# A change to a kernel

A Trainium2 kernel in Tile. Each change is traced through the code before it is run; then its result is given, and at the end why.

## The reference

~~~python
import jax, jax.numpy as jnp
from jax import lax
import numpy as np
D_MODEL = 1024
BATCH = 1
SEQ = 2048
DEPTH = 1
HEAD_DIM = 64
N_HEADS_FOX = D_MODEL // (2 * HEAD_DIM)
N_HEADS_SB = D_MODEL // (2 * HEAD_DIM)
D_FOX = N_HEADS_FOX * HEAD_DIM
D_SB = N_HEADS_SB * HEAD_DIM
D_MIX = D_FOX + D_SB
N_IN = 3 * D_FOX + 3 * D_SB + N_HEADS_FOX
BLOCK_Q = 128
D_FF = int(round(8 * D_MODEL / 3 / 64)) * 64
CONV_WIDTH = 3
N_MOD = 6
EPS = 1e-6
kernel_name = 'hybrid_fox_stickbreaking_convffn_adaln'
def rms_norm(x, g):
    xf = x.astype(jnp.float32)
    y = xf * lax.rsqrt(jnp.mean(xf * xf, axis=-1, keepdims=True) + EPS)
    return (y * g.astype(jnp.float32)).astype(x.dtype)
def split_heads(t, n_heads):
    B, S, _ = t.shape
    return t.reshape(B, S, n_heads, HEAD_DIM).transpose(0, 2, 1, 3)
def head_rms_norm(o, g):
    B, H, S, Dh = o.shape
    o = o.transpose(0, 2, 1, 3)
    return rms_norm(o, g.reshape(H, Dh)).reshape(B, S, H * Dh)
def to_blocks(t):
    B, H, S = t.shape[:3]
    nb = S // BLOCK_Q
    t = t.reshape((B, H, nb, BLOCK_Q) + t.shape[3:])
    return jnp.moveaxis(t, 2, 0)
def from_blocks(t):
    nb, B, H, bq, Dh = t.shape
    return jnp.moveaxis(t, 0, 2).reshape(B, H, nb * bq, Dh)
def forgetting_attention(q, k, v, log_f):
    S = q.shape[2]
    scale = HEAD_DIM ** -0.5
    F = jnp.cumsum(log_f.astype(jnp.float32), axis=-1)
    kpos = jnp.arange(S)
    nb = S // BLOCK_Q
    def one_block(args):
        i, q_blk, F_blk = args
        qpos = i * BLOCK_Q + jnp.arange(BLOCK_Q)
        s = jnp.einsum('bhqd,bhkd->bhqk', q_blk, k, preferred_element_type=jnp.float32) * scale
        s = s + F_blk[..., None] - F[:, :, None, :]
        causal = kpos[None, :] <= qpos[:, None]
        s = jnp.where(causal, s, -jnp.inf)
        p = jax.nn.softmax(s, axis=-1)
        return jnp.einsum('bhqk,bhkd->bhqd', p.astype(v.dtype), v)
    out = lax.map(one_block, (jnp.arange(nb), to_blocks(q), to_blocks(F)))
    return from_blocks(out)
def stick_breaking_attention(q, k, v):
    S = q.shape[2]
    scale = HEAD_DIM ** -0.5
    kpos = jnp.arange(S)
    nb = S // BLOCK_Q
    def one_block(args):
        i, q_blk = args
        qpos = i * BLOCK_Q + jnp.arange(BLOCK_Q)
        z = jnp.einsum('bhqd,bhkd->bhqk', q_blk, k, preferred_element_type=jnp.float32) * scale
        strict = kpos[None, :] < qpos[:, None]
        log_one_minus_beta = jnp.where(strict, jax.nn.log_sigmoid(-z), 0.0)
        rest = lax.cumsum(log_one_minus_beta, axis=3, reverse=True) - log_one_minus_beta
        log_a = jax.nn.log_sigmoid(z) + rest
        a = jnp.where(strict, jnp.exp(log_a), 0.0)
        return jnp.einsum('bhqk,bhkd->bhqd', a.astype(v.dtype), v)
    out = lax.map(one_block, (jnp.arange(nb), to_blocks(q)))
    return from_blocks(out)
def causal_depthwise_conv(u, w, b):
    C = u.shape[-1]
    y = lax.conv_general_dilated(
        u, w.astype(u.dtype).reshape(CONV_WIDTH, 1, C),
        window_strides=(1,), padding=[(CONV_WIDTH - 1, 0)],
        dimension_numbers=('NWC', 'WIO', 'NWC'), feature_group_count=C)
    return y + b.astype(u.dtype)
def setup_inputs(seed: int = 0) -> dict:
    key = jax.random.key(seed)
    ks = jax.random.split(key, 16)
    L, D = DEPTH, D_MODEL
    f32 = jnp.float32
    def nrm(k, shape, s):
        return jax.random.normal(k, shape, f32) * s
    return {
        'x': nrm(ks[0], (BATCH, SEQ, D), 1.0),
        'c': nrm(ks[1], (BATCH, D), 1.0),
        'w_ada': nrm(ks[2], (L, D, N_MOD * D), D ** -0.5),
        'b_ada': nrm(ks[3], (L, N_MOD * D), 0.02),
        'g_attn': 1.0 + nrm(ks[4], (L, D), 0.02),
        'w_in': nrm(ks[5], (L, D, N_IN), D ** -0.5),
        'b_fgate': 2.0 + nrm(ks[6], (L, N_HEADS_FOX), 0.5),
        'g_out_fox': 1.0 + nrm(ks[7], (L, D_FOX), 0.02),
        'g_out_sb': 1.0 + nrm(ks[8], (L, D_SB), 0.02),
        'w_out': nrm(ks[9], (L, D_MIX, D), D_MIX ** -0.5),
        'g_mlp': 1.0 + nrm(ks[10], (L, D), 0.02),
        'w_up': nrm(ks[11], (L, D, 2 * D_FF), D ** -0.5),
        'conv_w': nrm(ks[12], (L, CONV_WIDTH, 2 * D_FF), CONV_WIDTH ** -0.5),
        'conv_b': nrm(ks[13], (L, 2 * D_FF), 0.02),
        'w_down': nrm(ks[14], (L, D_FF, D), D_FF ** -0.5),
        'g_final': 1.0 + nrm(ks[15], (D,), 0.02),
    }
def reference(x, c, w_ada, b_ada, g_attn, w_in, b_fgate, g_out_fox, g_out_sb, w_out,
              g_mlp, w_up, conv_w, conv_b, w_down, g_final):
    sizes = [D_FOX, D_FOX, D_FOX, D_SB, D_SB, D_SB]
    offsets = np.cumsum(sizes).tolist()
    for l in range(DEPTH):
        mod = jax.nn.silu(c) @ w_ada[l] + b_ada[l]
        shift_a, scale_a, gate_a, shift_m, scale_m, gate_m = [
            m[:, None, :] for m in jnp.split(mod, N_MOD, axis=-1)]
        h = rms_norm(x, g_attn[l]) * (1.0 + scale_a) + shift_a
        proj = h @ w_in[l]
        q_f, k_f, v_f, q_s, k_s, v_s, f_logit = jnp.split(proj, offsets, axis=-1)
        log_f = jax.nn.log_sigmoid((f_logit + b_fgate[l]).astype(jnp.float32))
        o_fox = forgetting_attention(split_heads(q_f, N_HEADS_FOX), split_heads(k_f, N_HEADS_FOX),
                                     split_heads(v_f, N_HEADS_FOX), log_f.transpose(0, 2, 1))
        o_sb = stick_breaking_attention(split_heads(q_s, N_HEADS_SB), split_heads(k_s, N_HEADS_SB),
                                        split_heads(v_s, N_HEADS_SB))
        mix = jnp.concatenate([head_rms_norm(o_fox, g_out_fox[l]),
                               head_rms_norm(o_sb, g_out_sb[l])], axis=-1)
        x = x + gate_a * (mix @ w_out[l])
        h = rms_norm(x, g_mlp[l]) * (1.0 + scale_m) + shift_m
        u = causal_depthwise_conv(h @ w_up[l], conv_w[l], conv_b[l])
        u_gate, u_val = jnp.split(u, 2, axis=-1)
        x = x + gate_m * ((jax.nn.silu(u_gate) * u_val) @ w_down[l])
    return rms_norm(x, g_final)
_drawn_inputs = setup_inputs
def setup_inputs(seed=0):
    import zlib
    import numpy as np
    out = dict(_drawn_inputs(seed))
    spreads = {}
    factors = {'g_attn': 4.805,
     'g_out_fox': 7.924,
     'g_out_sb': 7.462,
     'g_mlp': 4.529,
     'conv_b': 5.551,
     'g_final': 2.85}
    for name, (base, spread) in spreads.items():
        noise = np.random.default_rng([zlib.crc32(name.encode()), seed]).standard_normal(out[name].shape)
        drawn = base * np.exp(spread * noise) if base else spread * noise
        out[name] = __import__('jax').numpy.asarray(drawn.astype(out[name].dtype))
    for name, factor in factors.items():
        out[name] = (out[name] * factor).astype(out[name].dtype)
    return out
~~~

## The kernel

This version passes the check below. Parts that the changes do not touch are left out, as marked.

~~~python
from contextlib import ExitStack
import concourse.bass as bass
import concourse.tile as tile
from concourse import mybir
from concourse._compat import with_exitstack
from concourse.masks import make_identity
F32 = mybir.dt.float32
F32R = mybir.dt.float32r
BF16 = mybir.dt.bfloat16
AF = mybir.ActivationFunctionType
ALU = mybir.AluOpType
PSUM = bass.MemoryType.PSUM
DRAM = bass.MemoryType.DRAM
P = 128
S = 2048
D = 1024
KT = D // P
HD = 64
NH = 8
NPAIR = 8
TB = 512
NTB = S // TB
DFF = 2752
NFULL = DFF // P
REST = DFF - NFULL * P
EPS = 1e-6
BIG = 1e30
@with_exitstack
def kernel_body(ctx: ExitStack, tc: tile.TileContext, x, c, w_ada, b_ada, g_attn, w_in, b_fgate,
                      g_out_fox, g_out_sb, w_out, g_mlp, w_up, conv_w, conv_b, w_down, g_final, out):
    nc = tc.nc
    x, out = x[0], out[0]
    w_ada, w_in, w_out, w_up, conv_w, w_down = w_ada[0], w_in[0], w_out[0], w_up[0], conv_w[0], w_down[0]
    def f(t):
        return t.bitcast(F32)
    def split(hi, lo, src, lo_engine=None):
        nc.scalar.activation(hi, src, AF.Copy)
        (lo_engine or nc.gpsimd).tensor_sub(lo, src, f(hi))
    const = ctx.enter_context(tc.tile_pool(name="const", bufs=1))
    dram = ctx.enter_context(tc.tile_pool(name="dram", bufs=1, space=DRAM))
    hs = [[dram.tile([P, 2, TB], F32, name=f"hs{t}_{k}") for k in range(KT)] for t in range(NTB)]
    os_ = [[dram.tile([P, TB], F32, name=f"os{p}_{t}") for t in range(NTB)] for p in range(NPAIR)]
    h2s = [dram.tile([P, 2, 2 * TB], F32, name=f"h2s{k}") for k in range(KT)]
    wos = [dram.tile([P, 2, D], F32, name=f"wos{k}") for k in range(KT)]
    x1s = [dram.tile([P, D], F32, name=f"x1s{t}") for t in range(S // P)]
    zs = [dram.tile([NH, TB], F32, name=f"zs{t}") for t in range(NTB)]
    fs = dram.tile([NH, S], F32, name="fs")
    rstd = [dram.tile([2 * NPAIR, TB], F32, name=f"rstd{t}") for t in range(NTB)]
    gate_m = dram.tile([P, D], F32, name="gate_m")
    ident = const.tile([P, P], F32, name="ident")
    make_identity(nc, ident)
    identb = const.tile([P, P], BF16, name="identb")
    make_identity(nc, identb)
    ones = const.tile([P, P], F32, name="ones")
    nc.vector.memset(ones, 1.0)
    masks = {}
    for kind, base in (("sb", -1), ("fox", 0)):
        m = masks[kind] = const.tile([P, P], BF16, name=f"mask_{kind}")
        nc.vector.memset(m, 0.0)
        nc.gpsimd.affine_select(out=m, in_=m, pattern=[[-1, P]], base=base, channel_multiplier=1,
                                compare_op=ALU.is_ge, fill=BIG)
    headsel = const.tile([P, 2], F32, name="headsel")
    nc.vector.memset(headsel, 0.0)
    nc.vector.memset(headsel[0:HD, 0:1], 1.0)
    nc.vector.memset(headsel[HD:P, 1:2], 1.0)
    var = [const.tile([P, 4, 2 * NPAIR], F32, name=f"var{t}") for t in range(NTB)]
    epsc = const.tile([P, 1], F32, name="epsc")
    nc.vector.memset(epsc, EPS)
    cols = const.tile([P, P], F32, name="cols")
    conv = const.tile([P, 4, 2 * NFULL + 1], F32, name="conv")
    cs = const.tile([P, KT], F32, name="cs")
    mod_a = const.tile([P, 2, KT], F32, name="mod_a")
    mod_m = const.tile([P, 2, KT], F32, name="mod_m")
    wf = [const.tile([P, KT, NH], F32R, name=f"wf{i}") for i in range(2)]
    bf_c = const.tile([NH, 1], F32, name="bf_c")
    R_C, R_GA, R_GM, R_GF, R_GS, R_BA = 0, 8, 16, 24, 28, 32
    def rms_scale(pool, xts, tag):
        n = len(xts)
        ss = pool.tile([P, n], F32, name=f"ss_{tag}", bufs=4)
        junk = pool.tile([P, D], BF16, name=f"junk_{tag}", bufs=1)
        for i, xt in enumerate(xts):
            nc.scalar.activation(junk, xt, AF.Square, accum_out=ss[:, i:i + 1])
        nc.scalar.activation(ss, ss, AF.Sqrt, bias=epsc, scale=1.0 / D)
        nc.vector.reciprocal(ss, ss)
        return ss
    def modulate(pool, pst, xts, mod, dest, done, tag, lo_engine=None, affine_dve=False):
        r = rms_scale(pool, xts, tag)
        n = len(xts) * P
        for i, xt in enumerate(xts):
            nc.vector.tensor_scalar_mul(xt, xt, r[:, i:i + 1])
        yield
        hs_ = []
        for kt in range(KT):
            ps = pst()
            for i, xt in enumerate(xts):
                nc.tensor.transpose(ps[:, i * P:(i + 1) * P], xt[:, kt * P:(kt + 1) * P], ident)
            hf = pool.tile([P, n], F32, name=f"hf_{tag}", bufs=2)
            if affine_dve:
                nc.vector.tensor_scalar(hf, ps[:, :n], mod[:, 0, kt:kt + 1], mod[:, 1, kt:kt + 1], ALU.mult, ALU.add)
            else:
                nc.scalar.activation(hf, ps[:, :n], AF.Identity, scale=mod[:, 0, kt:kt + 1], bias=mod[:, 1, kt:kt + 1])
            h = dest(kt)
            split(h[:, 0], h[:, 1], hf, lo_engine)
            hs_.append(h)
            if kt:
                done(kt - 1, hs_[kt - 1])
            yield
        done(KT - 1, hs_[-1])
        yield
    def drain(g):
        for _ in g:
            pass
    def interleave(main, n, fillers):
        live = [[g, k, 0] for g, k in fillers if g is not None]
        for i, _ in enumerate(main):
            tick()
            for e in live:
                while e[2] < (i + 1) * e[1] / n:
                    e[2] += 1
                    if next(e[0], StopIteration) is StopIteration:
                        e[2] = 1 << 30
        for e in live:
            while e[2] < e[1] and next(e[0], StopIteration) is not StopIteration:
                e[2] += 1
    pools = {}
    def open_pool(name, side=None, space=None):
        st = pools[name] = ExitStack()
        kw = dict(space=space) if space is not None else {}
        return st.enter_context(tc.tile_pool(name=name, bufs=1, side=side, reuse_waits="tile", **kw))
    def close_pool(*names):
        for name in names:
            pools.pop(name).close()
    psb = open_pool("psb", space=PSUM)
    psa = open_pool("psa", side="right", space=PSUM)
    sl_ = open_pool("sl")
    sb = open_pool("sb", side="right")
    px = open_pool("px", side="right")
    sm = open_pool("mod", side="right")
    def bank(pool, tag, bufs):
        return pool.tile([P, 512], F32, name=f"ps_{tag}", tag=tag, bufs=bufs)
    pj = lambda: bank(psa, "pj", 2)
    qk = lambda: bank(psb, "qk", 2)
    pt = lambda: bank(psb, "pt", 3)
    pv = lambda: bank(psb, "pv", 1)
    def load_x(tb):
        xts = [px.tile([P, D], F32, name="xt", tag="xt", bufs=4) for _ in range(TB // P)]
        for i, xt in enumerate(xts):
            nc.sync.dma_start(xt, x[tb * TB + i * P:tb * TB + (i + 1) * P, :])
        return xts
    def h_tile():
        return sl_.tile([P, 2, TB], F32R, name="hp", bufs=10)
    def wide():
        return f(h_tile()).rearrange("p a n -> p (a n)")
    NR = R_BA + 6 * KT
    rows = sm.tile([NR, P], F32, name="rows")
# ... lines 156 to 158 left out
    b = pv()
    nc.tensor.transpose(b[:, :NR], rows, ident[:NR, :NR])
    nc.vector.tensor_copy(cols[:, :NR], b[:, :NR])
    nc.scalar.activation(cs, cols[:, R_C:R_C + KT], AF.Silu)
    acc = [pj(), pj(), qk(), qk()]
    wsum0 = sm.tile([P, D], F32, name="wsum0")
    for kt in range(KT):
        w = [wide() if kt < 5 else sm.tile([P, D], F32, name="wa", bufs=6) for _ in range(2)]
        for i in range(2):
            nc.sync.dma_start(w[i], w_ada[kt * P:(kt + 1) * P, i * D:(i + 1) * D])
        for g in range(2):
            nc.tensor.matmul(acc[g][0:1, :], cs[:, kt:kt + 1], w[0][:, g * 512:(g + 1) * 512],
                             start=kt == 0, stop=kt == KT - 1)
        if kt == 0:
            nc.vector.tensor_scalar_mul(wsum0, w[1], cs[:, 0:1])
        else:
            nc.vector.scalar_tensor_tensor(wsum0, w[1], cs[:, kt:kt + 1], wsum0, ALU.mult, ALU.add)
    for g in range(2):
        nc.tensor.matmul(acc[2 + g][0:1, :], ones[:, 0:1], wsum0[:, g * 512:(g + 1) * 512], start=True, stop=True)
    xt0 = load_x(0)
    row = sm.tile([1, 2 * D], F32, name="row")
    for g in range(4):
        if g % 2:
            nc.vector.tensor_copy(row[:, g * 512:(g + 1) * 512], acc[g][0:1, :])
        else:
            nc.scalar.activation(row[:, g * 512:(g + 1) * 512], acc[g][0:1, :], AF.Copy)
    row16 = sm.tile([2 * KT, P], F32, name="row16")
    nc.sync.dma_start(row16, row)
    b = pv()
    nc.tensor.transpose(b[:, :2 * KT], row16, ident[:2 * KT, :2 * KT])
    nc.vector.tensor_add(mod_a[:, 1], b[:, 0:KT], cols[:, R_BA:R_BA + KT])
    nc.vector.tensor_add(mod_a[:, 0], b[:, KT:2 * KT], cols[:, R_BA + KT:R_BA + 2 * KT])
    nc.vector.scalar_tensor_tensor(mod_a[:, 0], mod_a[:, 0], 1.0, cols[:, R_GA:R_GA + KT], ALU.add, ALU.mult)
    wfr = sm.tile([P, KT, NH], F32, name="wfr")
    nc.sync.dma_start(wfr, w_in[:, 6 * 512:6 * 512 + NH].rearrange("(k p) n -> p k n", p=P))
    split(wf[0], wf[1], wfr)
    nc.sync.dma_start(bf_c, b_fgate.rearrange("o n -> n o"))
    close_pool("mod")
    sx = open_pool("sx", side="right")
    def forget_sums():
        carry = 0.0
        for t in range(NTB):
            z = px.tile([NH, TB], F32, name="fz", tag="hf_a", bufs=2)
            e = px.tile([NH, TB], F32, name="fe", tag="z", bufs=2)
            nc.sync.dma_start(z, zs[t])
            nc.scalar.activation(e, z, AF.Abs)
            nc.scalar.activation(e, e, AF.Exp, scale=-1.0)
            nc.scalar.activation(e, e, AF.Ln, bias=1.0)
            nc.vector.scalar_tensor_tensor(e, z, 0.0, e, ALU.min, ALU.subtract)
            nc.vector.tensor_tensor_scan(z, e, e, carry, ALU.add, ALU.bypass)
            carry = px.tile([NH, 1], F32, name="carry", bufs=2)
            nc.vector.tensor_copy(carry, z[:, TB - 1:TB])
            nc.sync.dma_start(fs[:, t * TB:(t + 1) * TB], z)
    def load_w(kind, p):
        base = (0 if kind == "fox" else 3 * 512) + p * P
        tiles = []
        for kt in range(KT):
            raw = sl_.tile([P, 3, P], F32, name="wraw", bufs=2)
            nc.sync.dma_start(raw, w_in[kt * P:(kt + 1) * P, base:base + 1024 + P].rearrange(
                "p (a n) -> p a n", n=P)[:, 0:9:4, :])
            w = sl_.tile([P, 2, 3, P], F32R, name="w", bufs=8)
            split(w[:, 0], w[:, 1], raw, nc.vector if kind == "sb" else None)
            tiles.append(w)
        return tiles
    def accumulate(acc, n, w, h, kt):
        for i, (a, bb) in enumerate(((0, 0), (0, 1), (1, 0))):
            nc.tensor.matmul(acc, w[kt][:, a, n], h[:, bb], start=kt == 0 and i == 0, stop=kt == KT - 1 and i == 2)
    def finish_proj(aq, ak, w, hts, res):
        Q = sb.tile([P, 2, 2, TB], F32R, name="Q", bufs=2)
        K = sb.tile([P, 2, TB], F32R, name="K", bufs=5)
        V = sb.tile([P, 4, 2, P], F32R, name="V", bufs=5)
        q2 = sl_.tile([P, 2, TB], F32R, name="q2", bufs=2)
        k2 = sl_.tile([P, 2, TB], F32R, name="q2", bufs=2)
        nc.scalar.activation(q2[:, 0], aq, AF.Copy, scale=-HD ** -0.5)
        nc.vector.scalar_tensor_tensor(q2[:, 1], aq, -HD ** -0.5, f(q2[:, 0]), ALU.mult, ALU.subtract)
        for h in range(2):
            for r in range(2):
                nc.sync.dma_start(f(Q[r * HD:(r + 1) * HD, h]), f(q2[h * HD:(h + 1) * HD]))
        split(k2[:, 0], k2[:, 1], ak, nc.vector)
        for h in range(2):
            for r in range(2):
                nc.sync.dma_start(f(K[r * HD:(r + 1) * HD, h]), f(k2[h * HD:(h + 1) * HD, r]))
        yield
        av = pj()
        for kt in range(KT):
            accumulate(av, 2, w, hts[kt], kt)
            if kt % 2:
                yield
        vT = sl_.tile([P, TB], F32, name="vT", tag="f512", bufs=2)
        nc.scalar.activation(vT, av, AF.Copy)
        b = pt()
        for t in range(4):
            nc.tensor.transpose(b[:, t * P:(t + 1) * P], vT[:, t * P:(t + 1) * P], ident)
        bv = b.rearrange("p (t h d) -> p t h d", t=4, h=2)
        split(V[:, :, :, 0:HD], V[:, :, :, HD:P], bv, nc.vector)
        res.append((Q, K, V))
        yield
    def proj(tb, w, res):
        hts = []
        aq, ak = pj(), pj()
        for kt in range(KT):
            h = h_tile()
            nc.sync.dma_start(f(h), hs[tb][kt])
            hts.append(h)
            accumulate(aq, 0, w, h, kt)
            accumulate(ak, 1, w, h, kt)
            yield
        yield from finish_proj(aq, ak, w, hts, res)
    def norm_proj(tb, xts, w, res):
        aq, ak = pj(), pj()
        z = px.tile([NH, TB], F32, name="z", bufs=2)
        hts = []
        def done(kt, h):
            hts.append(h)
            nc.sync.dma_start(hs[tb][kt], f(h))
            b = pt()
            for i, (a, bb) in enumerate(((0, 0), (0, 1), (1, 0))):
                nc.tensor.matmul(b[0:NH], wf[a][:, kt], h[:, bb], start=i == 0, stop=i == 2)
            if kt == 0:
                nc.vector.tensor_scalar_add(z, b[0:NH], bf_c)
            else:
                nc.vector.tensor_add(z, b[0:NH], z)
            accumulate(aq, 0, w, h, kt)
            accumulate(ak, 1, w, h, kt)
        yield from modulate(px, pt, xts, mod_a, lambda kt: h_tile(), done, "a", nc.vector if tb == 0 else None, tb > 0)
        nc.sync.dma_start(zs[tb], z)
        yield from finish_proj(aq, ak, w, hts, res)
        if tb == NTB - 1:
            forget_sums()
    def logits(kind, cw, need, qcols, hl, Q, K, last):
        b = qk()
        nc.tensor.matmul(b[:, :cw], Q[:, hl, 0, qcols], K[:, hl, :cw], start=True, stop=False)
        nc.tensor.matmul(b[:, :cw], Q[:, hl, 1, qcols], K[:, hl, :cw], start=False, stop=not last)
        if last:
            nc.tensor.matmul(b[:, need - P:need], identb, masks[kind], start=False, stop=True)
        return b
    def weighted(o, kts, blk, V, hl, first, last, diag, dve_hi=False):
        b = pt()
        at = sb.tile([P, 2, 2 * 2 * P], F32R, name="at", bufs=3)
        order = [(1, 0), (0, 0), (0, 1), (1, 1)]
        for i, (kk, qi) in enumerate(order):
            if not (diag and i == 0):
                nc.tensor.transpose(b[:, i * P:(i + 1) * P], blk(kts[kk], qi), ident)
# ... lines 302 to 309 left out
        for kk, kt in enumerate(kts):
            for w in range(2):
                rhs = at[:, w].rearrange("p (s q) -> p s q", q=P)[:, 0:4:3, :] if kk else at[:, w, P:3 * P]
                nc.tensor.matmul(o[:, 0:2 * P], V[kt // 4][:, kt % 4, hl, :], rhs,
                                 start=first and kk == 0 and w == 0, stop=last and kk == 1 and w == 1)
    def sb_head(j, qc, hl, Q, K, V, o):
        n = (2 * j + 2 + 3) // 4
        right = [None, None]
        for ch in range(n - 1, -1, -1):
            at = []
            for qi in range(2):
                need = min(512, (2 * j + qi + 1) * P - ch * 512)
                b = logits("sb", max(need, 2 * P), need, slice((qc + qi) * P, (qc + qi + 1) * P), hl, Q, K[ch],
                           ch == n - 1)
                r = sx.tile([P, 512 + 1], F32, name="r", bufs=8)
                a = sx.tile([P, 512], F32, name="a", bufs=8)
                nc.scalar.activation(r[:, :need], b[:, :need], AF.Sigmoid)
                nc.scalar.activation(a[:, :need], b[:, :need], AF.Sigmoid, scale=-1.0)
                if right[qi] is None:
                    nc.gpsimd.memset(r[:, need:need + 1], 1.0)
                else:
                    nc.gpsimd.tensor_copy(r[:, need:need + 1], right[qi][:, 0:1])
                rev = r[:, 0:need + 1][:, ::-1]
                nc.vector.tensor_tensor_scan(rev, rev, rev, 1.0, ALU.mult, ALU.bypass)
                (nc.vector if (ch + qi) % 3 == 0 else nc.gpsimd).tensor_mul(a[:, :need], a[:, :need], r[:, 1:need + 1])
                right[qi] = r
                at.append(a)
            yield
            nk = min(4, 2 * j + 2 - 4 * ch)
            for m in range(0, nk, 2):
# ... lines 340 to 343 left out
    def fox_head(j, qc, hl, Q, K, V, o, Fb, ls):
        n = (2 * j + 2 + 3) // 4
        rows_ = []
        for qi in range(2):
            W = (2 * j + qi + 1) * P
            a = sx.tile([P, S], F32, name="p", bufs=4)
            mn = None
            for ch in range(n):
# ... lines 352 to 355 left out
                m2 = sx.tile([P, 1], F32, name="mn", bufs=8)
# ... lines 357 to 368 left out
    def tick(n=1):
        for d in deferred:
            d[1] -= n
        while deferred and deferred[0][1] <= 0:
            deferred.pop(0)[0]()
    def attend(kind, p, tb, res, Fbs):
        Q = res[tb][0]
        K = [r[1] for r in res]
        V = [r[2] for r in res]
        oT = sb.tile([P, TB], F32, name="oT", bufs=2)
        if kind == "fox":
            ls = sx.tile([P, 2, 4], F32, name="ls", bufs=2)
        mp = p if kind == "fox" else p + 4
        def head_var(j2):
            sq = sx.tile([P, 2 * P], F32, name="sq", bufs=2)
            cols_ = slice(j2 * 2 * P, (j2 + 1) * 2 * P)
            nc.gpsimd.tensor_mul(sq, oT[:, cols_], oT[:, cols_])
            def reduce():
                b = pt()
                for t in range(2):
                    nc.tensor.matmul(b[:, 2 * t:2 * t + 2], sq[:, t * P:(t + 1) * P], headsel, start=True, stop=True)
                v = var[tb][:, 2 * j2:2 * j2 + 2, 2 * mp:2 * mp + 2]
                bv = b[:, 0:4].rearrange("p (t h) -> p t h", t=2)
                if kind == "fox":
                    l = ls[:, :, 2 * j2:2 * j2 + 2]
                    nc.vector.scalar_tensor_tensor(l, l, EPS, l, ALU.mult, ALU.mult)
                    nc.vector.scalar_tensor_tensor(v, bv, 1.0 / HD, l.rearrange("p h t -> p t h"), ALU.mult, ALU.add)
                else:
                    nc.vector.tensor_scalar(v, bv, 1.0 / HD, EPS, ALU.mult, ALU.add)
            deferred.append([reduce, 10])
        for j2 in range(2):
            j = 2 * tb + j2
            for hl in range(2):
                o = pv()
                if kind == "sb":
                    yield from sb_head(j, 2 * j2, hl, Q, K, V, o)
                else:
                    yield from fox_head(j, 2 * j2, hl, Q, K, V, o, Fbs[hl], ls)
                o2 = sb.tile([HD, 2 * P], F32, name="o2", bufs=2)
                nc.scalar.activation(o2, o[HD:P, 0:2 * P], AF.Copy)
                nc.vector.tensor_add(oT[hl * HD:(hl + 1) * HD, j2 * 2 * P:(j2 + 1) * 2 * P], o[0:HD, 0:2 * P], o2)
            head_var(j2)
        nc.sync.dma_start(os_[mp][tb], oT)
        yield
    def fold_out(gt):
        for kt in range(KT):
            raw = wide()
            nc.sync.dma_start(raw, w_out[kt * P:(kt + 1) * P, :])
            nc.vector.scalar_tensor_tensor(raw, raw, cols[:, R_GF + kt:R_GF + kt + 1], gt, ALU.mult, ALU.mult)
            for n in range(2):
                w = h_tile()
                split(w[:, 0], w[:, 1], raw[:, n * TB:(n + 1) * TB])
                nc.sync.dma_start(wos[kt][:, :, n * TB:(n + 1) * TB], f(w))
                yield
    def late_mod():
# ... lines 424 to 433 left out
        for k in range(4):
            nc.tensor.transpose(b[:, k * P:k * P + 2 * NFULL + 1], cr[:, k], ident[:2 * NFULL + 1, :2 * NFULL + 1])
        nc.vector.tensor_copy(conv, b.rearrange("p (k n) -> p k n", k=4)[:, :, 0:2 * NFULL + 1])
        yield
        late = ((2, 0), (5, 1), (3, None), (4, None))
        for part, gate in late:
            wsum = wide()
            for kt in range(KT):
                w = wide()
                nc.sync.dma_start(w, w_ada[kt * P:(kt + 1) * P, part * D:(part + 1) * D])
                if kt == 0:
                    nc.gpsimd.tensor_scalar_mul(wsum, w, cs[:, 0:1])
                else:
                    nc.gpsimd.tensor_scalar_mul(w, w, cs[:, kt:kt + 1])
                    nc.gpsimd.tensor_add(wsum, wsum, w)
                yield
            if gate is not None:
                gt = wide()
                nc.sync.dma_start(gt, b_ada[0:1, part * D:(part + 1) * D].to_broadcast([P, D]))
                for n in range(2):
                    b = pt()
                    nc.tensor.matmul(b, ones, wsum[:, n * 512:(n + 1) * 512], start=True, stop=True)
                    nc.vector.tensor_add(gt[:, n * 512:(n + 1) * 512], b, gt[:, n * 512:(n + 1) * 512])
                    yield
                if gate == 0:
                    yield from fold_out(gt)
                else:
                    nc.sync.dma_start(gate_m, gt)
            else:
# ... lines 463 to 466 left out
                nc.vector.tensor_add(mod_m[:, i], cb[:, 0:KT], cols[:, R_BA + part * KT:R_BA + (part + 1) * KT])
                yield
        nc.vector.scalar_tensor_tensor(mod_m[:, 0], mod_m[:, 0], 1.0, cols[:, R_GM:R_GM + KT], ALU.add, ALU.mult)
        yield
    units = [(k, p, tb) for k in ("sb", "fox") for p in range(4) for tb in range(NTB)]
    weights = {}
    results = {}
    def proj_gen(u, xts=None):
        kind, p, tb = u
        if tb == 0:
            weights[kind, p] = load_w(kind, p)
            results[kind, p] = []
        if (kind, p) == ("sb", 0):
            return norm_proj(tb, xts or load_x(tb), weights[kind, p], results[kind, p])
        return proj(tb, weights[kind, p], results[kind, p])
    HT = 2 * P
    def head_scale(tb, b, pool):
        v = var[tb].rearrange("p t h -> p (t h)")
        nc.scalar.activation(v, v, AF.Sqrt)
        nc.vector.reciprocal(v, v)
        nc.tensor.transpose(b[0:8 * NPAIR, 0:P], v, ident)
        r = pool.tile([8 * NPAIR, P], F32, name="rs", bufs=1)
        nc.vector.tensor_copy(r, b[0:8 * NPAIR, 0:P])
        for t in range(4):
            nc.sync.dma_start(rstd[tb][:, t * P:(t + 1) * P], r[2 * NPAIR * t:2 * NPAIR * (t + 1)])
    def load_o(u, p):
        o = p2a.tile([P, HT], F32, name="o", bufs=4)
        nc.sync.dma_start(o, os_[p][u // 2][:, (u % 2) * HT:(u % 2 + 1) * HT])
        return o
    def make_mix(u, mix, pool, loaded=()):
        for p in range(NPAIR):
            o = loaded.pop(0) if loaded else load_o(u, p)
            r = p2a.tile([P, HT], F32, name="r", bufs=4)
            for h in range(2):
                nc.sync.dma_start(r[h * HD:(h + 1) * HD],
                                  rstd[u // 2][2 * p + h:2 * p + h + 1,
                                               (u % 2) * HT:(u % 2 + 1) * HT].to_broadcast([HD, HT]))
            nc.gpsimd.tensor_mul(o, o, r)
            m = pool.tile([P, 2, HT], F32R, name="mix", bufs=8)
            split(m[:, 0], m[:, 1], o, nc.vector)
            mix.append(m)
            yield
    def out_proj(u, mix, x1_tile, acc_bank, xts):
        for t in range(2):
            row = u * HT + t * P
            xt = x1_tile()
            nc.sync.dma_start(xt, x[row:row + P, :])
# ... lines 514 to 526 left out
    def first_mix(loaded):
        mix = mix0
        for kt, _ in enumerate(make_mix(0, mix, p2a, loaded)):
            w = p2a.tile([P, 2, D], F32R, name=f"wo{kt}")
            nc.sync.dma_start(f(w), wos[kt])
            wo.append(w)
            yield
    def first_out():
        pair = sx.tile([P, S], F32, name="p", bufs=4)
        halves = [pair[:, :D], pair[:, D:]]
        yield from out_proj(0, mix0, lambda: halves.pop(0), lambda: bank(psc, "bc", 2), [])
    drain(proj_gen(units[0], xt0))
    lm = late_mod()
    Fbs = None
    tail = None
    for i, u in enumerate(units):
        kind, p, tb = u
        nxt = units[i + 1] if i + 1 < len(units) else None
# ... lines 545 to 548 left out
        if kind == "fox" and tb == 0:
            Fbs = [[sx.tile([P, TB], F32, name="Fb", bufs=9) for _ in range(NTB)] for _ in range(2)]
            for t in range(NTB):
                for h in range(2):
                    nc.sync.dma_start(Fbs[h][t],
                                      fs[2 * p + h:2 * p + h + 1, t * TB:(t + 1) * TB].to_broadcast([P, TB]))
        if kind == "fox":
            n = sum(2 * (2 + 2 * tb + j2 + 1) for j2 in range(2)) + 1
        else:
            n = sum(2 * (tb + 1 + 2 * tb + j2 + 1) for j2 in range(2)) + 1
        if i >= len(units) - 2:
            head_scale(i - len(units) + 2, pt(), sx)
        if nxt is None:
            drain(lm)
            close_pool("sl", "psa")
            psc = open_pool("psc", side="right", space=PSUM)
            p2a = open_pool("p2a")
            loaded = [load_o(0, p) for p in range(4)]
            wo = []
            tail = first_mix(loaded)
        interleave(attend(kind, p, tb, results[kind, p], Fbs), n,
                   [(nxt and proj_gen(nxt), KT + (9 if u[:2] == ("sb", 0) else 6)), (lm if kind == "fox" else None, 4), (tail, 12)])
    drain(first_out())
    tick(1 << 20)
    for t in range(2, NTB):
        head_scale(t, bank(psc, "bc", 2), p2a)
    close_pool("fx", "sb", "psb")
    psd = open_pool("psd", space=PSUM)
    hp_ = open_pool("hp2", side="right")
    wp = open_pool("wup", side="right")
    p2b = open_pool("p2b")
    def h2_tiles():
        return [hp_.tile([P, 2, 2 * TB], F32R, name="h2", bufs=8) for _ in range(KT)]
    h2 = h2_tiles()
    def finish_out(u, xts):
        sl = slice(u % 4 * HT, (u % 4 + 1) * HT)
        def dest(kt):
            if u < 4:
                return h2[kt][:, :, sl]
            return p2b.tile([P, 2, HT], F32R, name="h_m", bufs=2)
        def done(kt, h):
            if u >= 4:
                nc.sync.dma_start(h2s[kt][:, :, sl], f(h))
        return modulate(p2b, lambda: bank(psd, "t", 2), xts, mod_m, dest, done, "m")
    NU = S // HT
    def x1_tile():
        return p2b.tile([P, D], F32, name="x1", bufs=4)
# ... lines 596 to 600 left out
        xts = []
# ... lines 602 to 609 left out
    with ExitStack() as c3:
        sb = c3.enter_context(tc.tile_pool(name="sb3", bufs=1, reuse_waits="tile"))
        gf = sb.tile([P, D], F32, name="gf")
        nc.sync.dma_start(gf, g_final.rearrange("(o n) -> o n", o=1).to_broadcast([P, D]))
        gm = sb.tile([P, D], F32, name="gm")
        nc.sync.dma_start(gm, gate_m)
        halo = sb.tile([P, 2 * NFULL + 1, 2], F32, name="halo")
        nc.vector.memset(halo, 0.0)
        def load_up(col_sets):
            raw = wp.tile([P, KT, P], F32, name="wuraw", bufs=2)
            at = 0
            for col, n in col_sets:
                nc.sync.dma_start(raw[:, :, at:at + n], w_up[:, col:col + n].rearrange("(k p) n -> p k n", p=P))
                at += n
            w = wp.tile([P, 2, KT, P], F32R, name="wu", bufs=2)
            split(w[:, 0], w[:, 1], raw)
            return w
        def up(w, h2, tb, idx):
# ... lines 628 to 632 left out
            y = sb.tile([P, TB + 2], F32, name="y", bufs=3)
            u = sb.tile([P, TB], F32, name="u", bufs=4)
# ... lines 635 to 641 left out
        def load_down(ci):
            n = P if ci < NFULL else REST
            raw = sb.tile([P, D], F32, name="wdraw", bufs=1)
            for r in range(P // n):
                nc.sync.dma_start(raw[r * n:(r + 1) * n], w_down[ci * P:ci * P + n, :])
            nc.gpsimd.tensor_mul(raw, raw, gm)
            w = sb.tile([P, 2, D], F32R, name="wd", bufs=3)
            split(w[:, 0], w[:, 1], raw)
            return w
        def up_tile(ci, h2):
            g = sb.tile([P, 2, 2 * TB], F32R, name="g", bufs=4)
# ... lines 653 to 662 left out
            else:
                wg = load_up([(ci * P, REST), (DFF + ci * P, REST)])
                for tb in range(2):
                    sl = slice(tb * TB, (tb + 1) * TB)
                    ug = up(wg, h2, tb, 2 * NFULL)
                    sg = sb.tile([P, TB], F32, name="u", bufs=4)
                    nc.scalar.activation(sg[REST:P], ug[0:REST], AF.Silu)
                    nc.vector.tensor_mul(sg[REST:P], sg[REST:P], ug[REST:P])
                    gh = sb.tile([P, TB], F32R, name="gh", bufs=1)
# ... lines 672 to 674 left out
            return g
        def down(parts, acc, tail):
            for t in range(8):
                for n in range(2):
# ... lines 679 to 689 left out
        def finish(accs, row):
            r = rms_scale(sb, accs, "f")
            for i, a in enumerate(accs):
                nc.vector.scalar_tensor_tensor(a, a, r[:, i:i + 1], gf, ALU.mult, ALU.mult)
                nc.sync.dma_start(out[(row + i) * P:(row + i + 1) * P, :], a)
# ... lines 695 to 697 left out
        for job in jobs + [None]:
# ... lines 699 to 707 left out
            if pending is not None:
                (ps_, pc), pg = pending
                if pc == 0:
                    for t in range(8):
                        a = sb.tile([P, D], F32, name="acc", bufs=9)
# ... lines 713 to 722 left out
_INS = ['x', 'c', 'w_ada', 'b_ada', 'g_attn', 'w_in', 'b_fgate', 'g_out_fox', 'g_out_sb', 'w_out', 'g_mlp', 'w_up',
        'conv_w', 'conv_b', 'w_down', 'g_final']
def kernel(**inputs):
# ... lines 726 to 732 left out
    for name in _INS:
        a = _np.ascontiguousarray(inputs[name])
        arrays[f"in_{name}_dram"] = a
        args.append(nc.dram_tensor(f"in_{name}_dram", a.shape, _mybir.dt.from_np(a.dtype), kind="ExternalInput").ap())
    args.append(nc.dram_tensor("out_dram", (1, S, D), F32, kind="ExternalOutput").ap())
# ... lines 738 to 742 left out
~~~

## The check

Each version is built for the chip and then run in the instruction-level simulator with its race detector on. The run must end, and the outputs must be finite and agree with the reference within bounds. A version can fail by a data race, a semaphore race, a deadlock, NaN or inf, wrong values, a read of memory that it has not written, or a refusal by the build. The simulator fills memory that was never written with NaN and refuses most reads of bytes that still belong to an earlier tile. Tile gives a tile its slot at its first write; tiles of one tag take their slots in the order in which the code first writes them, while other ready work may be reordered; a deadlock over slots is found when the kernel is built. The race detector takes semaphore waits and drains, with what follows from them, as order. Queue order serves between TensorE's matmuls and transposes, except in the row-tile case below; on another engine it does not order a compute instruction's write after an earlier compute instruction's read, whatever the distance. It also counts as data races, when nothing orders them, two engines on one PSUM bank and 32-partition quadrant, reads included; two matmuls from different row tiles of one tiling mode into one bank and quadrant; and two Pool instructions in which different Q7 cores both read or both write the same 16 partitions, the cores being counted from each operand's start partition. A wait on an engine's compute instruction covers its earlier compute instructions. Most reads of SBUF or PSUM bytes last written under another tensor's name are refused, padding included.

## Change 1, to the kernel above

~~~diff
--- before.py
+++ after.py
@@ -43,6 +43,8 @@
     h2s = [dram.tile([P, 2, 2 * TB], F32, name=f"h2s{k}") for k in range(KT)]
     wos = [dram.tile([P, 2, D], F32, name=f"wos{k}") for k in range(KT)]
     x1s = [dram.tile([P, D], F32, name=f"x1s{t}") for t in range(S // P)]
+    vs = {k: [[dram.tile([P, 4, 2, P], F32, name=f"vs_{k}{p}_{t}") for t in range(NTB)] for p in range(2)]
+          for k in ("sb", "fox")}
     zs = [dram.tile([NH, TB], F32, name=f"zs{t}") for t in range(NTB)]
     fs = dram.tile([NH, S], F32, name="fs")
     rstd = [dram.tile([2 * NPAIR, TB], F32, name=f"rstd{t}") for t in range(NTB)]
@@ -71,20 +73,22 @@
     cs = const.tile([P, KT], F32, name="cs")
     mod_a = const.tile([P, 2, KT], F32, name="mod_a")
     mod_m = const.tile([P, 2, KT], F32, name="mod_m")
-    wf = [const.tile([P, KT, NH], F32R, name=f"wf{i}") for i in range(2)]
+    LO = 32
+    wf = const.tile([P, KT, LO + NH], F32R, name="wf")
     bf_c = const.tile([NH, 1], F32, name="bf_c")
     R_C, R_GA, R_GM, R_GF, R_GS, R_BA = 0, 8, 16, 24, 28, 32
-    def rms_scale(pool, xts, tag):
+    def rms_scale(pool, xts, tag, junk=None):
         n = len(xts)
         ss = pool.tile([P, n], F32, name=f"ss_{tag}", bufs=4)
-        junk = pool.tile([P, D], BF16, name=f"junk_{tag}", bufs=1)
+        if junk is None:
+            junk = pool.tile([P, D], BF16, name=f"junk_{tag}", bufs=1)
         for i, xt in enumerate(xts):
             nc.scalar.activation(junk, xt, AF.Square, accum_out=ss[:, i:i + 1])
         nc.scalar.activation(ss, ss, AF.Sqrt, bias=epsc, scale=1.0 / D)
         nc.vector.reciprocal(ss, ss)
         return ss
-    def modulate(pool, pst, xts, mod, dest, done, tag, lo_engine=None, affine_dve=False):
-        r = rms_scale(pool, xts, tag)
+    def modulate(pool, pst, xts, mod, dest, done, tag, lo_engine=None, affine_dve=False, junk=None):
+        r = rms_scale(pool, xts, tag, junk)
         n = len(xts) * P
         for i, xt in enumerate(xts):
             nc.vector.tensor_scalar_mul(xt, xt, r[:, i:i + 1])
@@ -163,7 +167,13 @@
     acc = [pj(), pj(), qk(), qk()]
     wsum0 = sm.tile([P, D], F32, name="wsum0")
     for kt in range(KT):
-        w = [wide() if kt < 5 else sm.tile([P, D], F32, name="wa", bufs=6) for _ in range(2)]
+        if kt < 5:
+            w = [wide(), wide()]
+        elif kt < KT - 1:
+            w = f(sb.tile([P, 2, 2, TB], F32R, name="Q", bufs=2)).rearrange("p h a n -> p h (a n)")
+            w = [w[:, 0], w[:, 1]]
+        else:
+            w = [f(sb.tile([P, 2, TB], F32R, name="K", bufs=5)).rearrange("p a n -> p (a n)") for _ in range(2)]
         for i in range(2):
             nc.sync.dma_start(w[i], w_ada[kt * P:(kt + 1) * P, i * D:(i + 1) * D])
         for g in range(2):
@@ -191,7 +201,8 @@
     nc.vector.scalar_tensor_tensor(mod_a[:, 0], mod_a[:, 0], 1.0, cols[:, R_GA:R_GA + KT], ALU.add, ALU.mult)
     wfr = sm.tile([P, KT, NH], F32, name="wfr")
     nc.sync.dma_start(wfr, w_in[:, 6 * 512:6 * 512 + NH].rearrange("(k p) n -> p k n", p=P))
-    split(wf[0], wf[1], wfr)
+    nc.gpsimd.memset(f(wf), 0.0)
+    split(wf[:, :, 0:NH], wf[:, :, LO:LO + NH], wfr)
     nc.sync.dma_start(bf_c, b_fgate.rearrange("o n -> n o"))
     close_pool("mod")
     sx = open_pool("sx", side="right")
@@ -211,22 +222,25 @@
             nc.sync.dma_start(fs[:, t * TB:(t + 1) * TB], z)
     def load_w(kind, p):
         base = (0 if kind == "fox" else 3 * 512) + p * P
+        n = 2 if p % 2 else 4
         tiles = []
         for kt in range(KT):
-            raw = sl_.tile([P, 3, P], F32, name="wraw", bufs=2)
-            nc.sync.dma_start(raw, w_in[kt * P:(kt + 1) * P, base:base + 1024 + P].rearrange(
-                "p (a n) -> p a n", n=P)[:, 0:9:4, :])
-            w = sl_.tile([P, 2, 3, P], F32R, name="w", bufs=8)
-            split(w[:, 0], w[:, 1], raw, nc.vector if kind == "sb" else None)
+            rows_ = w_in[kt * P:(kt + 1) * P]
+            raw = sl_.tile([P, 4, P], F32, name="wraw", bufs=2)
+            nc.sync.dma_start(raw[:, 0:2], rows_[:, base:base + 5 * P].rearrange("p (a n) -> p a n", n=P)[:, 0:5:4, :])
+            if n == 4:
+                nc.sync.dma_start(raw[:, 2:4], rows_[:, base + 1024:base + 1024 + 2 * P].rearrange("p (a n) -> p a n", n=P))
+            w = sl_.tile([P, 2, 4, P], F32R, name="w", bufs=8)
+            split(w[:, 0, 0:n], w[:, 1, 0:n], raw[:, 0:n], nc.vector if kind == "sb" or p < 1 else None)
             tiles.append(w)
         return tiles
     def accumulate(acc, n, w, h, kt):
         for i, (a, bb) in enumerate(((0, 0), (0, 1), (1, 0))):
             nc.tensor.matmul(acc, w[kt][:, a, n], h[:, bb], start=kt == 0 and i == 0, stop=kt == KT - 1 and i == 2)
-    def finish_proj(aq, ak, w, hts, res):
+    def finish_proj(kind, p, tb, aq, w, hts, res):
         Q = sb.tile([P, 2, 2, TB], F32R, name="Q", bufs=2)
         K = sb.tile([P, 2, TB], F32R, name="K", bufs=5)
-        V = sb.tile([P, 4, 2, P], F32R, name="V", bufs=5)
+        V = sb.tile([P, 4, 2, P], F32R, name="V", bufs=6)
         q2 = sl_.tile([P, 2, TB], F32R, name="q2", bufs=2)
         k2 = sl_.tile([P, 2, TB], F32R, name="q2", bufs=2)
         nc.scalar.activation(q2[:, 0], aq, AF.Copy, scale=-HD ** -0.5)
@@ -234,55 +248,71 @@
         for h in range(2):
             for r in range(2):
                 nc.sync.dma_start(f(Q[r * HD:(r + 1) * HD, h]), f(q2[h * HD:(h + 1) * HD]))
+        ak = pj()
+        for kt in range(KT):
+            accumulate(ak, 1, w, hts[kt], kt)
+            if kt % 2:
+                yield
         split(k2[:, 0], k2[:, 1], ak, nc.vector)
         for h in range(2):
             for r in range(2):
                 nc.sync.dma_start(f(K[r * HD:(r + 1) * HD, h]), f(k2[h * HD:(h + 1) * HD, r]))
         yield
-        av = pj()
-        for kt in range(KT):
-            accumulate(av, 2, w, hts[kt], kt)
-            if kt % 2:
-                yield
-        vT = sl_.tile([P, TB], F32, name="vT", tag="f512", bufs=2)
-        nc.scalar.activation(vT, av, AF.Copy)
-        b = pt()
-        for t in range(4):
-            nc.tensor.transpose(b[:, t * P:(t + 1) * P], vT[:, t * P:(t + 1) * P], ident)
-        bv = b.rearrange("p (t h d) -> p t h d", t=4, h=2)
-        split(V[:, :, :, 0:HD], V[:, :, :, HD:P], bv, nc.vector)
+        spill = vs[kind][p // 2][tb]
+        if p % 2:
+            nc.sync.dma_start(f(V), spill)
+        else:
+            V1 = sb.tile([P, 4, 2, P], F32R, name="V", bufs=6)
+            for i in range(2):
+                av = pj()
+                for t in range(2):
+                    tok = slice((2 * i + t) * P, (2 * i + t + 1) * P)
+                    for kt in range(KT):
+                        for m, (a, bb) in enumerate(((0, 0), (0, 1), (1, 0))):
+                            nc.tensor.matmul(av[:, t * 2 * P:(t + 1) * 2 * P], hts[kt][:, a, tok], w[kt][:, bb, 2:4],
+                                             start=kt == 0 and m == 0, stop=kt == KT - 1 and m == 2)
+                        if kt % 4 == 3:
+                            yield
+                av = av.rearrange("p (t e h d) -> p t e h d", t=2, e=2, h=2)
+                for e, v in enumerate((V, V1)):
+                    v = v[:, 2 * i:2 * i + 2]
+                    split(v[:, :, :, 0:HD], v[:, :, :, HD:P], av[:, :, e], nc.vector)
+            nc.sync.dma_start(spill, f(V1))
         res.append((Q, K, V))
         yield
-    def proj(tb, w, res):
+    def proj(kind, p, tb, w, res):
         hts = []
-        aq, ak = pj(), pj()
+        aq = pj()
         for kt in range(KT):
             h = h_tile()
             nc.sync.dma_start(f(h), hs[tb][kt])
             hts.append(h)
             accumulate(aq, 0, w, h, kt)
-            accumulate(ak, 1, w, h, kt)
-            yield
-        yield from finish_proj(aq, ak, w, hts, res)
+            if kt % 2:
+                yield
+        yield from finish_proj(kind, p, tb, aq, w, hts, res)
     def norm_proj(tb, xts, w, res):
-        aq, ak = pj(), pj()
-        z = px.tile([NH, TB], F32, name="z", bufs=2)
+        aq = pj()
+        z = px.tile([LO + NH, TB], F32, name="z", bufs=2)
         hts = []
         def done(kt, h):
             hts.append(h)
             nc.sync.dma_start(hs[tb][kt], f(h))
             b = pt()
-            for i, (a, bb) in enumerate(((0, 0), (0, 1), (1, 0))):
-                nc.tensor.matmul(b[0:NH], wf[a][:, kt], h[:, bb], start=i == 0, stop=i == 2)
+            for i in range(2):
+                nc.tensor.matmul(b[0:LO + NH], wf[:, kt], h[:, i], start=i == 0, stop=i == 1)
             if kt == 0:
-                nc.vector.tensor_scalar_add(z, b[0:NH], bf_c)
+                nc.vector.tensor_copy(z, b[0:LO + NH])
             else:
-                nc.vector.tensor_add(z, b[0:NH], z)
+                nc.vector.tensor_add(z, b[0:LO + NH], z)
             accumulate(aq, 0, w, h, kt)
-            accumulate(ak, 1, w, h, kt)
-        yield from modulate(px, pt, xts, mod_a, lambda kt: h_tile(), done, "a", nc.vector if tb == 0 else None, tb > 0)
-        nc.sync.dma_start(zs[tb], z)
-        yield from finish_proj(aq, ak, w, hts, res)
+        yield from modulate(px, pt, xts, mod_a, lambda kt: h_tile(), done, "a", nc.vector if tb == 0 else None, tb > 0,
+                            f(sb.tile([P, 2, 2 * 2 * P], F32R, name="at", bufs=3)).rearrange("p a n -> p (a n)"))
+        zl = px.tile([NH, TB], F32, name="zl", tag="hf_a", bufs=2)
+        nc.vector.tensor_scalar_add(zl, z[LO:LO + NH], bf_c)
+        nc.vector.tensor_add(zl, z[0:NH], zl)
+        nc.sync.dma_start(zs[tb], zl)
+        yield from finish_proj("sb", 0, tb, aq, w, hts, res)
         if tb == NTB - 1:
             forget_sums()
     def logits(kind, cw, need, qcols, hl, Q, K, last):
@@ -321,8 +351,8 @@
                 need = min(512, (2 * j + qi + 1) * P - ch * 512)
                 b = logits("sb", max(need, 2 * P), need, slice((qc + qi) * P, (qc + qi + 1) * P), hl, Q, K[ch],
                            ch == n - 1)
-                r = sx.tile([P, 512 + 1], F32, name="r", bufs=8)
-                a = sx.tile([P, 512], F32, name="a", bufs=8)
+                r = sx.tile([P, 512 + 1], F32, name="r", bufs=7)
+                a = sx.tile([P, 512], F32, name="a", bufs=7)
                 nc.scalar.activation(r[:, :need], b[:, :need], AF.Sigmoid)
                 nc.scalar.activation(a[:, :need], b[:, :need], AF.Sigmoid, scale=-1.0)
                 if right[qi] is None:
@@ -444,7 +474,10 @@
                 if kt == 0:
                     nc.gpsimd.tensor_scalar_mul(wsum, w, cs[:, 0:1])
                 else:
-                    nc.gpsimd.tensor_scalar_mul(w, w, cs[:, kt:kt + 1])
+                    if 0:
+                        nc.scalar.activation(w, w, AF.Copy, scale=cs[:, kt:kt + 1])
+                    else:
+                        nc.gpsimd.tensor_scalar_mul(w, w, cs[:, kt:kt + 1])
                     nc.gpsimd.tensor_add(wsum, wsum, w)
                 yield
             if gate is not None:
@@ -478,7 +511,7 @@
             results[kind, p] = []
         if (kind, p) == ("sb", 0):
             return norm_proj(tb, xts or load_x(tb), weights[kind, p], results[kind, p])
-        return proj(tb, weights[kind, p], results[kind, p])
+        return proj(kind, p, tb, weights[kind, p], results[kind, p])
     HT = 2 * P
     def head_scale(tb, b, pool):
         v = var[tb].rearrange("p t h -> p (t h)")
@@ -490,13 +523,13 @@
         for t in range(4):
             nc.sync.dma_start(rstd[tb][:, t * P:(t + 1) * P], r[2 * NPAIR * t:2 * NPAIR * (t + 1)])
     def load_o(u, p):
-        o = p2a.tile([P, HT], F32, name="o", bufs=4)
+        o = p2a.tile([P, HT], F32, name="o", bufs=3)
         nc.sync.dma_start(o, os_[p][u // 2][:, (u % 2) * HT:(u % 2 + 1) * HT])
         return o
     def make_mix(u, mix, pool, loaded=()):
         for p in range(NPAIR):
             o = loaded.pop(0) if loaded else load_o(u, p)
-            r = p2a.tile([P, HT], F32, name="r", bufs=4)
+            r = p2a.tile([P, HT], F32, name="r", bufs=3)
             for h in range(2):
                 nc.sync.dma_start(r[h * HD:(h + 1) * HD],
                                   rstd[u // 2][2 * p + h:2 * p + h + 1,
@@ -563,11 +596,11 @@
             close_pool("sl", "psa")
             psc = open_pool("psc", side="right", space=PSUM)
             p2a = open_pool("p2a")
-            loaded = [load_o(0, p) for p in range(4)]
+            loaded = [load_o(0, p) for p in range(3)]
             wo = []
             tail = first_mix(loaded)
         interleave(attend(kind, p, tb, results[kind, p], Fbs), n,
-                   [(nxt and proj_gen(nxt), KT + (9 if u[:2] == ("sb", 0) else 6)), (lm if kind == "fox" else None, 4), (tail, 12)])
+                   [(nxt and proj_gen(nxt), nxt and (KT + 16 if nxt[:2] == ("sb", 0) else KT + 2 if nxt[1] % 2 else KT + 10)), (lm if kind == "fox" and 4 * p + tb >= 1 else None, 5), (tail, 12)])
     drain(first_out())
     tick(1 << 20)
     for t in range(2, NTB):
~~~

### Trace

1. The hunks in diff order.
 - DRAM spill tiles `vs`.
 - `wf` becomes one tile `[P, KT, 40]`, with the low half at column 32.
 - `rms_scale` and `modulate` take a `junk` argument.
 - Preamble weights for kt 5..7 move from `wa` to tags `Q` and `K` of `sb`.
 - `wf` gets a memset, then two split writes.
 - `load_w`: `wraw` and `w` grow to 4 groups; odd p fills only 2.
 - `finish_proj`: K accumulates after Q, and V is computed token-major for two pairs, spilled for odd p; tag `V` has 6 slots.
 - `proj` and `norm_proj`: one `pj` bank up front, `z` on 40 partitions, new `zl`, junk from tag `at`.
 - `r` and `a` drop to 7 slots.
 - `late_mod` gets an `if 0` branch.
 - `o` and `r` of `p2a` drop to 3, with 3 preloads.
 - `interleave` gets new step budgets.

2. `wf`: `nc.gpsimd.memset(f(wf), 0.0)` writes all 40 columns, then the split fills 0:8 and 32:40. The matmul writes `b[0:40]`, and columns 8..31 give zeros. `z` rows 0..7 hold hi·h and rows 32..39 hold lo·h. Before, the products were hi·hi, hi·lo and lo·hi; lo·lo is now added, which is harmless. `zl` takes `z[32:40]` plus `bf_c`, then adds `z[0:8]`; that tensor_tensor has both inputs at partition 0. The first operation has one tensor input in quadrant 1 and a pointer scalar in quadrant 0; the Trainium skill's list of instructions refused for differing start partitions does not name tensor_scalar. Closed.

3. Preamble: kt 5 and 6 take the two `Q` tiles (8192 B, viewed `[P, 2, 1024]`), and kt 7 takes two `K` tiles. Each half is written by its own DMA before matmul, vector and scalar-pointer reads. `finish_proj` later rewrites all of Q and K through four DMAs each. Closed.

4. `load_w`: Q and K come from `rows_[:, base:base + 5 * P]`, groups 0 and 4, i.e. base and base+512. V comes from base+1024, two pairs wide. For sb p=2 the end is 1536+256+1024+256 = 3072, inside 3080. For odd p the split covers only `0:n` with n=2, and the odd branch never reads `2:4`. Closed.

5. V arithmetic: lhsT is `hts[kt][:, a, tok]` `[128,128]`, rhs `[128, 2, 128]`, output 256 columns. Token rows come out directly, column order (e, h, d), which matches `av` rearranged as `p (t e h d)`. t=0 finishes before t=1 opens. The Trainium skill says a first matmul clears bits over the bank and not data, so t=0's finished sums stay. Each split reads one PSUM operand on VectorE. Closed.

6. PSUM slots: `aq` slot 0, `ak` slot 1, `av` i=0 reuses 0 once Q is evacuated, `av` i=1 reuses 1 once K is. None of these waits on later work. Closed.

7. V slots: at attend (p even, tb=2) tiles V0..V2 live, proj tb=3 adds V3 and the spill tile: 5. At attend (p odd, tb=3) four live, and the next even pair adds two: 6 of 6. The spill tile is released by its own DMA. Slots come from a free pool, so the long-lived V0 does not block a ring. The odd pair's `nc.sync.dma_start(f(V), spill)` reads `vs[kind][p // 2][tb]`, written when p-1 passed the same tb, four units earlier. Closed.

8. Space in the sb phase, bytes per partition with 32 B padding: const 5568; `sl` 40960+4096+32768+8192 = 86016; `sb` 16384+20480+24576+12288+4096+2048 = 79872; `px` 24768; `sx` 14560+14336+2048 = 30944. The sum is 227168 against 229376 (the older sum of about 223360 already exceeds 208 KiB, so the 16 KiB scratch cannot be charged here). Tag `f512` loses its printed user; if a left-out line of `late_mod` still uses it, 4096 more would overflow. The cuts 8→7 and 4→3 are what this limit would call for without it. Open, with modest weight.

9. Step budgets. `interleave` advances each filler while `e[2] < (i + 1) * e[1] / n`, and afterwards while `e[2] < e[1]`. So a generator gets at most `e[1]` calls of `next` from one `interleave` when main yields n times; anything past that never runs unless the generator is resumed later. Do the new budgets cover the generators?
 - Odd proj: 4 yields in `proj`, 4 in the K loop, 1 after K, 1 final = 10. Budget KT+2 = 10.
 - Even proj: 4+4+1+8+1 = 18 (V loop: 2 i × 2 t × yields at kt 3 and 7). Budget KT+10 = 18.
 - `norm_proj`: `modulate` 1+8+1 = 10, then 4+1+8+1 = 14, together 24. Budget KT+16 = 24.
 The first two have nothing after their last yield. Their results are appended before it.

10. `norm_proj` does have code after the last yield: `if tb == NTB - 1: forget_sums()`. Reaching it takes a 25th `next`. In the old code the generator had 10+6 = 16 yields and the budget was KT+9 = 17, exactly one more. With 24 calls the tb=3 generator halts at the last `yield` of `finish_proj`.

11. Can something else supply the 25th call? It is the filler of unit ("sb", 0, 2). There n = 2·(3+5) + 2·(3+6) + 1 = 35. `sb_head` has one printed yield per chunk (3 chunks for both j=4 and j=5) and, by that formula, one per pair of key tiles (5 and 6), plus the final yield of `attend`: 35. The pair yield is in left-out lines of `sb_head`; only a main longer than n would give an extra call. At i=34 the bound is 35·24/35 = 24, so `e[2]` stops at 24. The tail loop also stops at 24. The generator is not kept after that; `drain` is used for unit 0, `lm` and `first_out`, not for this generator. Dropping a suspended generator does not run what follows the yield.

12. Consequence: `fs` is written only in `forget_sums`, by `nc.sync.dma_start(fs[:, t * TB:(t + 1) * TB], z)`. At ("fox", 0, 0) the loop issues `nc.sync.dma_start(Fbs[h][t], fs[2 * p + h:...])`. No instruction ever wrote `fs`, so these DMAs read a DRAM tile without contents. Left to run, NaN would go into every fox logit, but the unwritten read comes first.

13. Remaining: junk in `at` is 4096 B, written four times and released; three preloaded `o` tiles match 3 slots, each freed after its split; the `if 0` branch is dead. Nothing there.

14. Ranking: the skipped `forget_sums` holds on every schedule, being fixed while the program is written out. The space question of step 8 is only possible. The forecast is a failure by reading `fs`, which was never written; the left-out yields of `sb_head` are the main uncertainty.

Verdict before the run: it reads memory that it has not written, or goes out of bounds (chance of passing: 8 in 100).

### Result

The version produced NaN or inf.

~~~text
NonfiniteError: fs_176 has 65536 nan elements, 100%
~~~

## Trying a fix

Steps 9 to 12 found this: `KT + 16` gives 24 calls, one short of reaching `forget_sums()`. In `fs_176`, the 65536 NaN elements, 100%, match one `Fb` broadcast of 128 by 512. One repair is to supply the 25th `next`; the budget line is the fault.

~~~diff
--- before.py
+++ after.py
@@ -601,5 +601,5 @@
             tail = first_mix(loaded)
         interleave(attend(kind, p, tb, results[kind, p], Fbs), n,
-                   [(nxt and proj_gen(nxt), nxt and (KT + 16 if nxt[:2] == ("sb", 0) else KT + 2 if nxt[1] % 2 else KT + 10)), (lm if kind == "fox" and 4 * p + tb >= 1 else None, 5), (tail, 12)])
+                   [(nxt and proj_gen(nxt), nxt and (KT + 17 if nxt[:2] == ("sb", 0) else KT + 2 if nxt[1] % 2 else KT + 10)), (lm if kind == "fox" and 4 * p + tb >= 1 else None, 5), (tail, 12)])
     drain(first_out())
     tick(1 << 20)
~~~

With `KT + 17` the tb=3 generator gets 25 calls, so `forget_sums()` runs after its last yield and fills all of `fs` before the fox units read it. The other budgets already match 10 and 18 yields with nothing behind them. The restored call reuses tags `hf_a` and `z` of `px` and adds `carry`, as the earlier kernel did. A small risk is a fault in the fox phase that the NaN hid, or a space total raised by `carry`. Chance of passing: 88 in 100.

The patched version passed the check.

The run confirms that the 25th call reaches `forget_sums()` and that the restored `carry` still fits; it was not run on a chip. The patch cures the fault and gives up no part of the change. The budget stays a hand-kept count, so a further yield in `norm_proj` or `finish_proj` would need it raised again. The budgets of 10 and 18 have no spare call either, but nothing stands behind those yields.

## Why change 1 failed

`interleave` gives a filler at most `e[1]` calls of `next`, as long as `main` yields no more than `n` times, and code behind the last yield needs one call more than there are yields. The rule comes from the code, the NaN fill from the check. Before the change, 16 yields stood against `KT + 9` = 17; that spare call protected `forget_sums`.

A chip would be harmed too: the instructions writing `fs` are absent from the program, so the fox logits would take whatever HBM held.

The trace in hindsight. The forecast named the right fault, though the result is classed as NaN or inf and not as a read of unwritten memory. Steps 9 to 12 decided it and hold, and the patched version, which changes only the budget, passed. Step 11 rested partly on left-out lines of `sb_head`: a main longer than 35 would have given the extra call, and the message shows that none came. Step 8's space doubt is settled, since the version built and ran. The pass shows no second fault behind the first.

To carry over. When a change alters the yields of a generator driven by a fixed number of `next` calls, recount both and check that code after the last `yield` still gets its extra call.
